# A change to a kernel

A Trainium2 kernel in raw Bass. Each change is traced through the code before it is run; then its result is given, and at the end why.

## The inputs

From the reference program:

~~~python
D_MODEL = 1024
BATCH = 1
SEQ = 256
DEPTH = 2
N_A = DEPTH // 2
N_B = DEPTH - N_A
M_HEADS = 4
M_DQK = 128
M_DV = D_MODEL // M_HEADS
M_CHUNK = 64
M_SPLITS = [M_HEADS * M_DQK, 2 * M_HEADS * M_DQK, 2 * M_HEADS * M_DQK + M_HEADS * M_DV,
            2 * M_HEADS * M_DQK + 2 * M_HEADS * M_DV, 2 * M_HEADS * M_DQK + 2 * M_HEADS * M_DV + M_HEADS]
M_IN = 2 * M_HEADS * M_DQK + 2 * M_HEADS * M_DV + 2 * M_HEADS
A_HEADS = 8
A_DH = D_MODEL // A_HEADS
ROT_DIM = A_DH // 4
ROPE_THETA = 500000.0
MOBA_BLOCK = 256
MOBA_TOPK = 3
Q_BLOCK = 128
D_FF = 2816
CONV_W = 3
EPS = 1e-6
D_CONV = 512
CONV_WIDTH = 31
N_HEADS = 8
D_HEAD_OUT = 64
D_ATTN = N_HEADS * D_HEAD_OUT
D_MIX = D_CONV + D_ATTN
Q_LORA = 256
KV_LORA = 128
N_IDX_HEADS = 8
D_IDX = 64
TOPK_MAX = 256
N_BUCKETS = 32
MAX_DISTANCE = 128
SPLIT_SIZES = (D_CONV, D_CONV, D_CONV, Q_LORA, KV_LORA, D_IDX, N_IDX_HEADS, D_ATTN)
D_IN_PROJ = sum(SPLIT_SIZES)
_drawn_inputs = setup_inputs
def setup_inputs(seed=0):
    out = dict(first_inputs(seed))
    for name, value in second_inputs(seed + 1).items():
        if name != "x":
            out[name + "_2"] = value
    return out
def setup_inputs(seed=0):
    import zlib
    import numpy as np
    out = dict(_drawn_inputs(seed))
    spreads = {}
    factors = {'kv_norm': 3.752,
     'k_norm': 4.663,
     'b_norm': 5.331,
     'b_q_norm': 4.8,
     'f_conv_b': 2.697,
     'conv_b_2': 3.037,
     'conv_ln_b_2': 4.277,
     'conv_ln_g_2': 2.87,
     'q_norm_g_2': 3.891,
     'kv_norm_g_2': 4.371,
     'g_post_2': 2.717}
    for name, (base, spread) in spreads.items():
        noise = np.random.default_rng([zlib.crc32(name.encode()), seed]).standard_normal(out[name].shape)
        drawn = base * np.exp(spread * noise) if base else spread * noise
        out[name] = __import__('jax').numpy.asarray(drawn.astype(out[name].dtype))
    for name, factor in factors.items():
        out[name] = (out[name] * factor).astype(out[name].dtype)
    return out
~~~

## The kernel

This version passes the check below. Parts that the changes do not touch are left out, as marked.

~~~python
from contextlib import ExitStack
import numpy as np
import concourse.bass as bass
from concourse import mybir
F32 = mybir.dt.float32
ALU = mybir.AluOpType
ACT = mybir.ActivationFunctionType
AX = mybir.AxisListType
P = 128
T = 256
TB = T // P
D = 1024
DC = D // P
EPS = 1e-6
M_HEADS, M_DQK, M_DV = 4, 128, 256
A_DH = 128
ROT = A_DH // 4
HALF = ROT // 2
D_FF = 2816
FF_STEPS = D_FF // 256
DEPTH = 2
D_CONV, TAPS = 512, 31
CC = D_CONV // P
IDX_HEADS, D_IDX = 8, 64
KV_LORA = 128
TOPK = 64
IDX_ORDER = ((0, 2), (1, 3), (4, 6), (5, 7), (0, 2, 4, 6), (1, 3, 5, 7))
BUCKETS, MAX_DISTANCE = 32, 128
NEG = -1e30
CAUSAL = -3.0e38
PICKED = -3.4e38
RING = 8
DIAG = P + T
COLS = {}
# ... lines 35 to 42 left out
NCOL = -(-_n // P) * P
PIECES = []
# ... lines 45 to 50 left out
NTURN = NCOL // P
CONST = {}
# ... lines 53 to 58 left out
NCONST = _n
def shape_constants():
    c = np.zeros((P, NCONST), np.float32)
    def put(name, a):
        c[:a.shape[0], CONST[name][0]:CONST[name][0] + a.shape[1]] = a
# ... lines 64 to 92 left out
def model(nc, I, out):
    with ExitStack() as ctx:
        def sb(name, shape):
            return ctx.enter_context(nc.sbuf_tensor(name, shape, F32))
        sems = {}
        def S(name):
            if name not in sems:
                sems[name] = ctx.enter_context(nc.semaphore(name))
            return sems[name]
        ring = sb("ring", [P, RING, 2048])
# ... lines 103 to 105 left out
        xg = sb("xg", [P, DC, T])
# ... lines 107 to 109 left out
        ones = sb("ones", [P, T])
# ... lines 111 to 115 left out
        sml = sb("sml", [P, 192])
        mod = sb("mod", [P, DEPTH, 24])
        cact = sb("cact", [P, 8])
        pb = [ctx.enter_context(nc.psum_tensor(f"bank{i}", [P, 512], F32)) for i in range(8)]
        def W(a, b):
            return work[:, a:b]
        def pc(name, w, at=0):
            a = CONST[name][0] + at
            return consts[:, a:a + w]
        def col(name, i):
            return cols[:, bass.ds(COLS[name][0] + i, 1)]
        def three(ap, n):
            return ap.rearrange("p (a b) -> p a b", a=n)
# ... lines 129 to 135 left out
        m_gw = W(8192, 8704).rearrange("p (k n) -> p k n", k=DC)
# ... lines 137 to 139 left out
        M_O_BANK = (7, 7, 2, 3)
        m_sqn = sq[:, 0:4, :]
        rows = W(9856, 11904)[0:36, :].rearrange("p (a t) -> p a t", a=8)
        scratch = nc.dram_tensor("bias_rows", (8, 3 * P), F32)
        gain_row = nc.dram_tensor("gain_row", (1, D), F32)
        skewed = nc.dram_tensor("bias_skewed", (8, P * (3 * P + 1)), F32)
        pstage = three(W(0, NCOL), NTURN)
        a_norm_rows = W(11776, 11904)[0:8, :]
# ... lines 148 to 167 left out
        def spaced(at, step):
            return three(W(at, at + 2 * step), 2)[:, :, 0:P]
# ... lines 170 to 209 left out
        diag = three(ms[:, 0:T], TB)
        def cut(w, c, n=256):
            return w.rearrange("(k p) n -> p k n", p=P)[:, :, c:c + n]
        def place(n):
            if n < 12:
                return n % RING
            if n < 20:
                return n % 4 + 4
            if n < 28:
                return n % 4
            if n < 36:
                return n % 4 + 4
            return (n + 4) % RING
        def slot(n):
            return ring[:, place(n), :]
# ... lines 225 to 229 left out
        t_x = [sq[:, 2 * i:2 * i + 2, :].rearrange("p a b -> p (a b)").rearrange("p (k n) -> p k n", k=4)
               for i in range(4)]
        def slot8(n):
            return slot(n).rearrange("p (k n) -> p k n", k=8)
        gain_all = slot(56)[:, 0:D]
# ... lines 235 to 240 left out
        O_VAL, O_GATE, O_GC, O_CQ, O_KV, O_GA = 0, 512, 1024, 1536, 1792, 1992
# ... lines 242 to 259 left out
        ring_count, before = [], []
# ... lines 261 to 265 left out
        def arrived(eng, n):
            eng.wait_ge(S(f"ring{place(n)}"), ring_count[n])
        def product(eng, n):
            eng.wait_ge(S("product"), n + 1)
        OUT_PARTS = (((0, 512), (512, 1024)), ((0, 512), (512, 768), (768, 1024)))
        OUT_BY_ACT = 3
        MIX_BANK = ((6, 7), (4, 5))
        IDX_BANK = (7, 0, 1, 2, 4, 6)
        VAL_BANK = (5, 3)
        O_BANK = (4, 5, 4, 0)
        X, CQ, KV, MEAN, VAR, OUT = range(6)
        def sums(l, i):
            return 4 + 4 * l + (0, 1, None, 2, 3)[i] + 1
        def sums_on_pe(l, i):
            return 4 + 5 * l + i + 1
        def logs(l, i):
            return 4 + 4 * l + (0, 1, 2, None, 3)[i] + 1
        def root_no(l, i):
            return 7 + 6 * l + (0, 1, 2, None, 3, 4)[i]
        X_BANK = (1, 2, 3, 6)
        def x_quarter(m):
            return I["x"][0].rearrange("(b p) n -> p b n", p=P)[:, :, 256 * m:256 * m + 256]
        block = ctx.enter_context(nc.Block())
        @block.sync
        def _(sp):
            def load(n):
                if before[n] is not None:
                    product(sp, before[n])
                for dst, src in loads[n]:
                    sp.dma_start(dst, src).then_inc(S(f"ring{place(n)}"), 16)
            def load_up(f, i, par, first=False):
                up = I["f_w_up"][f].rearrange("(k p) n -> p k n", p=P)
                if not first:
                    sp.wait_ge(S("up_done"), FF_STEPS * f + i - 1)
                for j, c in enumerate((i * 256, D_FF + i * 256)):
                    sp.dma_start(fring[:, par, j, :].rearrange("p (k n) -> p k n", k=8),
                                 up[:, :, bass.ds(c, 256)]).then_inc(S(f"f_up{par}"), 16)
            def load_down(f, i, par, first=False):
                down = I["f_w_down"][f].rearrange("(k p) n -> p k n", p=P)
                if not first:
                    sp.wait_ge(S("down_done"), FF_STEPS * f + i - 1)
                sp.dma_start(fring[:, par, 2, :].rearrange("p (k n) -> p k n", k=2),
                             down[:, bass.ds(2 * i, 2), :]).then_inc(S(f"f_down{par}"), 16)
            def load_ada(l, k):
                src = I["w_ada_2"][l].rearrange("(k p) n -> p k n", p=P)
                for half in range(2):
                    sp.wait_ge(S("ada_free"), 2 * (8 * l + k) + half + 1)
                    sp.dma_start(f_ada[:, half, :].unsqueeze(1),
                                 src[:, bass.ds(k, 1), 1536 * half:1536 * half + 1536])\
                        .then_inc(S(f"ada{half}"), 16)
            def ffn_loads(f):
                sp.wait_ge(S("up_done"), FF_STEPS * f + 1)
                load_up(f, 2, FF_STEPS * f % 2)
                with sp.Fori(0, 4) as j:
                    for s in range(2):
                        load_up(f, 2 * j + s + 3, (FF_STEPS * f + s + 1) % 2)
                        load_down(f, 2 * j + s + 2, (FF_STEPS * f + s) % 2)
                        load_ada(f, 2 * j + s)
                load_down(f, FF_STEPS - 1, (FF_STEPS * f + FF_STEPS - 1) % 2)
            sp.dma_start(ident, I["consts"][:, 0:P]).then_inc(S("ident_in"), 16)
            sp.dma_start(a_norm_rows, I["a_norm"].rearrange("l (c p) -> (l c) p", p=P)).then_inc(S("a_in"), 16)
            first_w = cut(I["a_w_in"][0], 0)
            for m, sem in enumerate(("first_w", "x_in1", "x_in2", "ring0")):
                sp.dma_start(slot8(0)[:, 2 * m:2 * m + 2, :], first_w[:, 2 * m:2 * m + 2, :]).then_inc(S(sem), 16)
            for n in range(1, RING):
                if n == 4:
                    sp.wait_ge(S("param_in"), 16 * len(PIECES))
                load(n)
            for i in (0, 1):
                load_up(0, i, i, True)
                load_down(0, i, i, True)
            for n in range(8, 20):
                load(n)
            sp.wait_ge(S("rows_out"), 16)
            row = 3 * P + 1
            sp.dma_start(bass.AP(skewed, 0, [[row, P], [P * row, 8], [1, 3 * P]]),
                         bass.AP(scratch, 0, [[0, P], [3 * P, 8], [1, 3 * P]])).then_inc(S("bias_skewed"), 16)
            ffn_loads(0)
            sp.wait_ge(S("up_done"), FF_STEPS)
            for n in range(20, 24):
                load(n)
            for i in (0, 1):
                load_up(1, i, 1 - i)
                load_down(1, i, 1 - i)
            for n in range(24, 36):
                load(n)
            ffn_loads(1)
            sp.wait_ge(S("up_done"), 2 * FF_STEPS)
            for n in range(36, 40):
                load(n)
            sp.wait_ge(S("bias_skewed"), 16)
            for dst, at, wide in ((biasT[:, :, 0:P], 2 * P - 1, P), (biasT[:, :, P:DIAG], P - 1, T)):
                sp.dma_start(dst, bass.AP(skewed, at, [[3 * P, P], [P * row, 8], [1, wide]])).then_inc(S("bias_in"), 16)
            sp.wait_ge(S("down_done"), 2 * FF_STEPS)
            for l in range(DEPTH):
# ... lines 361 to 365 left out
                for n in (range(40, 48) if l == 0 else range(48, 64)):
                    load(n)
            sp.wait_ge(S("gains_set"), 2)
            sp.dma_start(bass.AP(gain_row, 0, [[1, P], [P, DC]]), gains[1][1],
# ... lines 370 to 379 left out
        def _(pool):
            nc.gpsimd.memset(ones[:, :], 1.0).then_inc(S("preset"), 1)
            nc.gpsimd.memset(sml[:, 180:181], EPS).then_inc(S("preset"), 1)
            nc.gpsimd.memset(m_gw[:, :, :], 0.0).then_inc(S("preset"), 1)
            nc.gpsimd.memset(work[0:8, 12160:12288], NEG).then_inc(S("preset"), 1)
        @block.scalar
        def _(act):
            done = [0]
            def link(ins):
                done[0] = done[0] + 1
                ins.then_inc(S("act_step"), 1)
                return done[0]
            def after(n):
                act.wait_ge(S("act_step"), n)
            def tables(name):
                act.preload_act_table_set(name)
            LN_EXP, SIGMOID, SILU = "natural_log_exp_and_others", "sigmoid_and_others", "silu_and_others"
            def guess(nn, tmp, dst):
                if nn >= 1:
                    act.wait_ge(S("rstd_done"), nn)
                nc.scalar.activation(dst, tmp, ACT.Exp, scale=-0.5).then_inc(S("guess_done"), 1)
            roots_of_ms = [0]
            def root_of_ms(nn, src, tmp, dst):
                roots_of_ms[0] += 1
                act.wait_ge(S("ms_done"), roots_of_ms[0])
                if nn >= 1:
                    act.wait_ge(S("rstd_done"), nn)
                after(link(nc.scalar.activation(tmp, src, ACT.Ln)))
                guess(nn, tmp, dst)
            def root(nn, sums_done, logs_done, bank, size, at=0):
                act.wait_ge(S("ss_done"), sums_done)
                if nn >= 1:
                    act.wait_ge(S("rstd_done"), nn)
                nc.scalar.activation(lny[:, at:at + T], bank, ACT.Ln, scale=1.0 / size, bias=sml[:, 180:181])\
                    .then_inc(S("ln_done"), 1)
                act.wait_ge(S("ln_done"), logs_done)
                guess(nn, lny[:, at:at + T], rstd[:, at:at + T])
            def squares(k):
                tables(LN_EXP)
                for m in range(4):
                    act.wait_ge(S("h_ready"), 4 * k + m + 1)
                    nc.scalar.activation(sq[:, 2 * m:2 * m + 2, :], hT[:, 2 * m:2 * m + 2, :],
                                         ACT.Square).then_inc(S("sq_done"), 1)
            for m in range(4):
                act.dma_start(x_rows[:, :, 256 * m:256 * m + 256], x_quarter(m)).then_inc(S(f"x_in{m}"), 16)
            tables(LN_EXP)
            for m in range(4):
                act.wait_ge(S("xg_ready"), 2 * m + 2)
                nc.scalar.activation(hT[:, 2 * m:2 * m + 2, :], three(pb[X_BANK[m]][:, :], 2), ACT.Copy)\
                    .then_inc(S("h_ready"), 1)
            flat = {"f_conv_w0": I["f_conv_w"][0].rearrange("j (c p) -> j c p", p=P),
                    "f_conv_w1": I["f_conv_w"][1].rearrange("j (c p) -> j c p", p=P),
                    "f_conv_b0": I["f_conv_b"][0].rearrange("(c p) -> c p", p=P),
                    "f_conv_b1": I["f_conv_b"][1].rearrange("(c p) -> c p", p=P)}
            for name, first, r, m in PIECES:
                src = I[name] if name in I else flat[name]
                if name in ("kv_norm", "k_norm"):
                    src = src.rearrange("(c p) -> c p", p=P)
                elif name == "conv_w_2":
                    src = src.rearrange("l j (c p) -> (l j c) p", p=P)
                elif name in I:
                    src = src.rearrange("l (c p) -> (l c) p", p=P)
                elif "conv_w" in name:
                    src = src.rearrange("j c p -> (j c) p")
                act.dma_start(pstage[r % P:r % P + m, r // P, :], src[first:first + m, :])\
                    .then_inc(S("param_in"), 16)
            act.dma_start(consts[:, P:NCONST], I["consts"][:, P:NCONST]).then_inc(S("const_in"), 16)
            act.wait_ge(S("preset"), 3)
            w = I["a_w_in"][0].rearrange("(k p) n -> p k n", p=P)
            act.dma_start(m_gw[:, :, 0:4], w[:, :, 3072:3076]).then_inc(S("gw_in"), 16)
            act.dma_start(m_gw[:, :, 32:36], w[:, :, 3076:3080]).then_inc(S("gw_in"), 16)
            act.dma_start(sml[0:4, 160:161], I["a_b_gates"][0, 0, :].unsqueeze(1)).then_inc(S("gw_in"), 16)
            act.dma_start(sml[32:36, 160:161], I["a_b_gates"][0, 1, :].unsqueeze(1)).then_inc(S("gw_in"), 16)
            act.dma_start(sml[0:BUCKETS, 161:169], I["rel_bias_2"]).then_inc(S("const_in"), 16)
            act.dma_start(sml[:, 64:96], I["k_norm"][0:ROT].partition_broadcast(P)).then_inc(S("gbc_in"), 16)
            act.dma_start(sml[:, 96:128], I["b_q_norm"][0, 0:ROT].partition_broadcast(P)).then_inc(S("gbc_in"), 16)
            act.wait_ge(S("x_turned"), 4)
            act.wait_ge(S("h_ready"), 4)
            squares(0)
            act.wait_ge(S("params_turned"), 2)
            nc.scalar.activation(cols[:, 0:512], pb[4][:, :], ACT.Copy).then_inc(S("cols_done"), 1)
            nc.scalar.activation(cols[:, 512:NCOL], pb[5][:, 0:NCOL - 512], ACT.Copy)\
                .then_inc(S("cols_done"), 1)
            root(0, 1, 1, pb[5][:, 0:T], D)
            act.wait_ge(S("rowsT_done"), 1)
            nc.scalar.activation(work[0:8, 11904:12160], pb[6][0:8, 0:T], ACT.Copy, scale=KV_LORA ** 0.5)\
                .then_inc(S("rows_done"), 1)
            act.wait_ge(S("rows_done"), 1)
            act.wait_ge(S("preset"), 4)
            act.dma_start(scratch.ap(), work[0:8, 11904:12288]).then_inc(S("rows_out"), 16)
            act.wait_ge(S("fabs_done"), 1)
            after(link(nc.scalar.activation(rows[32:36, 2, :], rows[32:36, 1, :], ACT.Exp, scale=-1.0)))
            nc.scalar.activation(rows[32:36, 3, :], rows[32:36, 2, :], ACT.Ln, bias=1.0)\
                .then_inc(S("fln_done"), 1)
            for s in range(4):
                product(act, 4 + s)
                if s == 0:
                    act.wait_ge(S("rcol_done"), 1)
                for b in range(TB):
                    nc.scalar.activation(m_v[:, b, 256 * s:256 * s + 256], pb[(6 + s) % 8][:, 256 * b:256 * b + 256],
# ... lines 480 to 483 left out
            def decay(h):
                act.wait_ge(S("m_tmp"), h + 1)
                if h == 0:
                    act.wait_ge(S("ccol_done"), 1)
                e = m_e[h % 2]
                nc.scalar.activation(e[:, 0:T], e[:, 0:T], ACT.Exp, bias=sml[:, h:h + 1])\
                    .then_inc(S("m_exp"), 1)
                nc.scalar.activation(e[:, T:DIAG], e[:, T:DIAG], ACT.Exp, bias=sml[:, 4 + h:5 + h])\
                    .then_inc(S("m_exp"), 1)
            def numer(h):
                act.wait_ge(S("m_num_done"), h + 1)
                bank = pb[h % 2][:, :].rearrange("p (a b) -> p a b", a=2)
                nc.scalar.activation(m_num[:, 2 * h:2 * h + 2, :], bank, ACT.Copy).then_inc(S("m_num_out"), 1)
                if h >= 2:
                    act.wait_ge(S("m_sqs"), h - 1)
                nc.scalar.activation(m_sqn[:, 2 * (h % 2):2 * (h % 2) + 2, :], bank, ACT.Square)\
                    .then_inc(S("m_num_out"), 1)
# ... lines 501 to 513 left out
            def ffn(f):
                def step(g, i, par, plain=False):
# ... lines 516 to 521 left out
                    for v in range(2):
                        for c in range(2):
                            n = 22 * v + 2 * i + c
                            nc.scalar.activation(f_t[v][:, c, :], f_u[:, v, c, 0:T], ACT.Identity,
                                                 bias=col(f"f_conv_b{f}", n),
                                                 scale=col(f"f_conv_w{f}", n)).then_inc(S("tap0_done"), 1)
                    act.wait_ge(S("gate_conv"), g + 1)
                    nc.scalar.activation(f_sg.rearrange("p (a b) -> p a b", a=2), f_t[1], ACT.Silu)\
# ... lines 530 to 547 left out
            def rows_out(s):
                product(act, 16 + s)
                dst = (a_kt, a_qt, a_v)[s // 4]
                for b in range(TB):
                    c = 256 * (s % 4)
                    nc.scalar.activation(dst[:, b, c:c + 256], pb[banks[s]][:, 256 * b:256 * b + 256],
                                         ACT.Copy, scale=rcol[:, b:b + 1]).then_inc(S("tok_out"), 1)
            def head_squares(i):
                act.wait_ge(S("tok_out"), 8 * (i + 1))
                if i == 0:
                    act.wait_ge(S("rows_out"), 16)
                if i == 1:
                    act.wait_ge(S("rot_done"), 1)
                src = (a_kt, a_qt)[i]
                nc.scalar.activation(a_sq, src.rearrange("p a b -> p (a b)"), ACT.Square)\
                    .then_inc(S("hsq_done"), 1)
                root_of_ms(4 + i, sml[:, 0:16], sml[:, 16:32], sml[:, 32:48])
# ... lines 565 to 602 left out
            def values_out(n):
                if n in (3, 7):
                    rows_out(9 + (n + 1) // 4)
# ... lines 606 to 639 left out
            def layer(l):
                tables(LN_EXP)
                for m in range(4):
                    act.wait_ge(S("h_ready"), 4 * (4 + l) + m + 1)
                    nc.scalar.activation(xr[:, 2 * m + 1, 0:T], hT[:, 2 * m + 1, :], ACT.Copy,
                                         scale=gains[l][0][:, 2 * m + 1:2 * m + 2]).then_inc(S("xr_odd"), 1)
# ... lines 646 to 648 left out
                def shift(k):
                    act.wait_ge(S("xn_done"), 8 * l + k + 1)
                    nc.scalar.activation(xg[:, k, :], xg[:, k, :], ACT.Identity, bias=mod[:, l, k:k + 1])\
                        .then_inc(S("xs_done"), 1)
                def tap0(c):
                    act.wait_ge(S("glu_done"), 4 * l + c + 1)
                    if l > 0:
                        act.wait_ge(S("yn_done"), l)
                    nc.scalar.activation(b_y[:, c, :], b_a[:, c, 0:T], ACT.Identity,
                                         bias=col("conv_b_2", 4 * l + c),
                                         scale=col("conv_w_2", 124 * l + c)).then_inc(S("conv0_done"), 1)
                def tokens_out(b):
                    act.wait_ge(S("xn_done"), 8 * DEPTH)
                    for half in range(2):
                        act.wait_ge(S("h_turned"), 4)
                        nc.scalar.activation(h_tok[:, b, 512 * half:512 * half + 512], pb[4 + 2 * b + half][:, :], ACT.Copy)\
                            .then_inc(S("tokens_cp"), 1)
# ... lines 666 to 764 left out
        def _(pe):
            mm = nc.tensor.matmul
            def feat(n, bank, x, w=None, nk=DC, chunks=2, at=0, x_ready=None, last_of_slot=True):
                w = slot8(n) if w is None else w
                arrived(pe, n)
                for c in range(chunks):
                    for k in range(nk):
                        if c == 0 and x_ready is not None:
                            x_ready(k)
                        last = mm(bank[:, T * c:T * (c + 1)], w[:, k, at + P * c:at + P * (c + 1)], x[:, k, :],
                                  start=(k == 0), stop=(k == nk - 1))
                return last.then_inc(S("product"), 1) if last_of_slot else last
            def token(n, bank, x, x_ready=None):
                arrived(pe, n)
                for b in range(TB):
                    for k in range(DC):
                        if b == 0 and x_ready is not None:
                            x_ready(k)
                        last = mm(bank[:, T * b:T * (b + 1)], x[:, k, P * b:P * (b + 1)], slot8(n)[:, k, :],
                                  start=(k == 0), stop=(k == DC - 1))
                last.then_inc(S("product"), 1)
            def ss(n, bank, src=None):
                pe.wait_ge(S("sum_done"), n)
                mm(bank, ones[:, 0:P], sq[:, 0, :] if src is None else src, start=True, stop=True).then_inc(S("ss_done"), 1)
            def token_rstd(bank):
                for b in range(TB):
                    last = nc.tensor.transpose(bank[:, P * b:P * (b + 1)], rstd[:, P * b:P * (b + 1)], ident)
                last.then_inc(S("rcol_turned"), 1)
            def xg_ready(base):
                return lambda k: pe.wait_ge(S("xg_ready"), base + k + 1)
            pe.wait_ge(S("preset"), 1)
            for _ in range(4):
                mm(pb[5][:, 0:T], ones[:, 0:P], ones[:, :], start=True, stop=True)
            def turn_x(m):
                pe.wait_ge(S(f"x_in{m}"), 32 if m in (1, 2) else 16)
                for c in range(2):
                    for b in range(TB):
                        last = nc.tensor.transpose(pb[X_BANK[m]][:, T * c + P * b:T * c + P * b + P],
                                                   x_rows[:, b, P * (2 * m + c):P * (2 * m + c + 1)], ident)
                last.then_inc(S("x_turned"), 1)
            pe.wait_ge(S("ident_in"), 16)
            pe.wait_ge(S("a_in"), 16)
            nc.tensor.transpose(pb[7][:, 0:8], a_norm_rows, ident[0:8, 0:8]).then_inc(S("a_norm_turned"), 1)
            turn_x(0)
            pe.wait_ge(S("first_w"), 16)
            for k in range(DC):
                if k in (1, 3, 5):
                    turn_x(k // 2 + 1)
                if k == 6:
                    pe.wait_ge(S("ring0"), 16)
                pe.wait_ge(S("xg_ready"), k + 1)
                for c in range(2):
                    last = mm(pb[0][:, T * c:T * (c + 1)], slot8(0)[:, k, P * c:P * (c + 1)], xg[:, k, :],
                              start=(k == 0 and c == 0), stop=(k == DC - 1), skip_group_check=True)
            last.then_inc(S("product"), 1)
            pe.wait_ge(S("preset"), 2)
            pe.wait_ge(S("h_ready"), 4)
            feat(1, pb[1], xg)
            feat(2, pb[2], xg)
            pe.wait_ge(S("param_in"), 16 * len(PIECES))
            for bank, r0, r1 in ((pb[4], 0, 4), (pb[5], 4, NTURN)):
                for r in range(r0, r1):
                    last = nc.tensor.transpose(bank[:, P * (r - r0):P * (r - r0 + 1)], pstage[:, r, :], ident)
                last.then_inc(S("params_turned"), 1)
            feat(3, pb[3], xg)
            pe.wait_ge(S("cols_done"), 2)
            ss(1, pb[5][:, 0:T])
            pe.wait_ge(S("const_in"), 32)
            mm(pb[6][0:8, 0:3 * P], sml[0:BUCKETS, 161:169], pc("bucket", 3 * P)[0:BUCKETS, :],
               start=True, stop=True).then_inc(S("rowsT_done"), 1)
            pe.wait_ge(S("gw_in"), 64)
            for k in range(DC):
                last = mm(pb[4][0:64, 0:T], m_gw[:, k, :], xg[:, k, :], start=(k == 0), stop=(k == DC - 1))
            last.then_inc(S("m_gate_proj"), 1)
            pe.wait_ge(S("rstd_done"), 1)
            token_rstd(pb[5])
            pe.wait_ge(S("rows_done"), 1)
            token(4, pb[6], xg)
            token(5, pb[7], xg)
# ... lines 844 to 852 left out
            head_row = pc("head_row", 4 * P)[0:4, :]
            def spread(h, row, sem):
                last = mm(pb[4 + h // 2][:, T * (h % 2):T * (h % 2 + 1)], head_row[:, P * h:P * (h + 1)], row,
                          start=True, stop=True)
                if h % 2:
                    last.then_inc(S(sem), 1)
            spread(0, rows[0:4, 6, :], "m_spread")
            spread(1, rows[0:4, 6, :], "m_spread")
# ... lines 861 to 863 left out
            def m_scores(h):
                if h == 0:
                    pe.wait_ge(S("m_k_out"), 2)
                if h >= 2:
                    pe.wait_ge(S("m_p"), h - 1)
                bank = pb[2 + h % 2]
                mm(bank[:, 0:T], m_k[:, h, 0:P], m_q[:, h, :], start=True, stop=True)
                mm(bank[:, T:DIAG], m_k[:, h, P:T], m_q[:, h, P:T], start=True, stop=True)\
                    .then_inc(S("m_scores"), 1)
            def m_square_sum(h):
                pe.wait_ge(S("m_sqs"), h + 1)
                mm(pb[6][0:4, T:2 * T], pc("head_col", 16)[:, 4 * h:4 * h + 4], m_sqn[:, 2 * (h % 2), :],
                   start=False, stop=(h == 3), skip_group_check=True).then_inc(S("m_sums"), 1)
            m_scores(0)
            m_scores(1)
# ... lines 879 to 903 left out
            def gate_product(h, c, ks):
                for k in ks:
                    last = mm(pb[M_O_BANK[h]][:, T * c:T * (c + 1)], slot8(8 + h)[:, k, P * c:P * (c + 1)], xg[:, k, :],
                              start=(k == 0), stop=(k == DC - 1))
                return last
# ... lines 909 to 930 left out
            def turn_ada(f, m):
                if m >= 4:
                    pe.wait_ge(S("mod_red"), 6 * f + m - 3)
                for c in range(4):
                    last = nc.tensor.transpose(pb[4 + m % 4][:, P * c:P * (c + 1)],
                                               f_acc[:, P * (4 * m + c):P * (4 * m + c + 1)], ident)
                last.then_inc(S("ada_turned"), 1)
            def ffn(f, nth):
                g0 = FF_STEPS * f
                def up_plain(g, par, turn, x_ready, between):
# ... lines 941 to 951 left out
                    last.then_inc(S("up_done"), 1)
                def up(g, par, first=False):
                    pe.wait_ge(S("s_ready"), g - f)
                    val, gate = [fring[:, par, j, :].rearrange("p (k n) -> p k n", k=8) for j in range(2)]
                    for c in range(2):
# ... lines 957 to 975 left out
                        last.then_inc(S("up_chunk" if c == 0 else "up_done"), 1)
                def down(g, par, turn, first=False, end=False):
                    pe.wait_ge(S(f"f_down{par}"), 16 * turn)
                    pe.wait_ge(S("act_ready"), g + 1)
# ... lines 980 to 1094 left out
            def heads_out(ks):
                for k in ks:
                    pe.wait_ge(S("o_out"), k + 1)
                    for c in range(2):
                        last = mm(pb[0][:, T * c:T * (c + 1)], slot8(28)[:, k, P * c:P * (c + 1)], a_oT[:, k, :],
                                  start=(k == 0 and c == 0), stop=(k == DC - 1), skip_group_check=True)
                return last
# ... lines 1102 to 1107 left out
            def layer(l):
                n = 32 + 16 * l
                def turn_tokens(b, half, chunks):
                    for c in chunks:
                        last = nc.tensor.transpose(pb[4 + 2 * b + half][:, P * (c % 4):P * (c % 4) + P],
                                                   hT[:, c, P * b:P * (b + 1)], ident)
                    return last
                def glu(load, i, between):
                    x, wide = (xr, T + 1) if i == 0 else (xg, T)
                    arrived(pe, load)
# ... lines 1118 to 1145 left out
                def kv_sum():
                    pe.wait_ge(S("cq_out"), 6 * l + 6)
                    pe.wait_ge(S("cqn_done"), l + 1)
                    mm(pb[6][:, 0:T], ones[:, 0:P], sq[:, 2, :], start=True, stop=True).then_inc(S("ss_done"), 1)
                    for b in range(TB):
                        last = nc.tensor.transpose(pb[4][:, 8 * b:8 * b + 8], widx_row[64:72, P * b:P * (b + 1)],
                                                   ident[64:72, 64:72])
                    last.then_inc(S("wcol_turned"), 1)
# ... lines 1154 to 1156 left out
                if l == 1:
                    pe.wait_ge(S("tokens_cp"), 2)
                feat(n + 2, pb[4], xg, x_ready=lambda k: pe.wait_ge(S("xs_done"), 8 * l + k + 1))
                arrived(pe, n + 3)
                for at, wide in ((0, P), (P, 72)):
# ... lines 1162 to 1177 left out
                pe.wait_ge(S("wcol_done"), l + 1)
                feat(n + 6, pb[4], b_cqn, w=w_qidx, nk=2, at=0, last_of_slot=False).then_inc(S("qi_proj"), 1)
                feat(n + 6, pb[6], b_cqn, w=w_qidx, nk=2, at=256, last_of_slot=False)\
                    .then_inc(S("qi_proj"), 1)
# ... lines 1182 to 1203 left out
                def conv_gates(i):
                    m, c, half = i // 4, i // 2 % 2, i % 2
                    if i == 0:
                        arrived(pe, n + 9)
                        pe.wait_ge(S("relu_done"), 6 * l + 6)
                    if i == 4:
                        arrived(pe, n + 10)
                    for k in range(4 * half, 4 * half + 4):
                        last = mm(pb[7 - m][:, T * c:T * (c + 1)], slot8(n + 9 + m)[:, k, P * c:P * (c + 1)],
                                  xg[:, k, :], start=(k == 0), stop=(k == DC - 1))
                    if i % 4 == 3:
                        last.then_inc(S("product"), 1)
# ... lines 1216 to 1305 left out
                def turn_back(b):
                    pe.wait_ge(S("out_cp"), 2 * b + 2)
                    pe.wait_ge(S("diag_done"), b + 1)
                    for m in range(4):
                        for c in range(2):
                            at = 256 * m + P * c
                            last = mm(pb[m][:, T * c + P * b:T * c + P * b + P], b_ytok[:, b, at:at + P],
                                      diag[:, b, :], start=True, stop=True)
                        if b == 1:
                            last.then_inc(S("y_turned"), 1)
# ... lines 1316 to 1322 left out
        def _(dve):
            v = nc.vector
            done = [0, 0]
            def link(ins):
                ins.then_inc(S("dve_step"), 1)
                done[1] += 1
                return done[0] + done[1]
            def after(n):
                dve.wait_ge(S("dve_step"), n)
            def then(ins):
                after(link(ins))
            def mean_square(logs_done, bank, dst, size):
                dve.wait_ge(S("ln_done"), logs_done)
                then(v.tensor_scalar(dst, bank, -0.5 / size, -0.5 * EPS, ALU.mult, ALU.add))
            def newton(nn, a, y, t, by=None):
                dve.wait_ge(S("guess_done"), nn + 1)
                then(v.tensor_tensor(t, y, a, ALU.mult))
                then(v.tensor_tensor(t, t, y, ALU.mult))
                if by is not None:
                    then(v.tensor_tensor(y, y, by, ALU.mult))
                v.scalar_tensor_tensor(y, t, 1.5, y, ALU.add, ALU.mult).then_inc(S("rstd_done"), 1)
                dve.wait_ge(S("rstd_done"), nn + 1)
            def fold(x, n, last):
                while n > 2:
                    n //= 2
                    then(v.tensor_tensor(x[:, 0:n, :], x[:, 0:n, :], x[:, n:2 * n, :], ALU.add))
                v.tensor_tensor(x[:, 0, :], x[:, 0, :], x[:, 1, :], ALU.add).then_inc(S(last), 1)
            def gained(k, dst, name, sem, at=0, pairs=range(4)):
                for c in range(2 * pairs[0], 2 * pairs[-1] + 2):
                    if c % 2 == 0:
                        dve.wait_ge(S("h_ready"), 4 * k + c // 2 + 1)
                    v.tensor_scalar(dst[:, c, :], hT[:, c, :], col(name, at + c), None, ALU.mult)\
                        .then_inc(S(sem), 1)
            def fold_pairs(sem, base):
                for m in range(1, 4):
                    dve.wait_ge(S(sem), base + m + 1)
                    then(v.tensor_tensor(sq[:, 0:2, :], sq[:, 0:2, :], sq[:, 2 * m:2 * m + 2, :], ALU.add))
                v.tensor_tensor(sq[:, 0, :], sq[:, 0, :], sq[:, 1, :], ALU.add).then_inc(S("sum_done"), 1)
            def residual_norm(k):
                fold_pairs("sq_done", 4 * k)
            def s_forms(par, turn):
                dve.wait_ge(S(f"f_up{par}"), 32 * turn)
                val, gate = [fring[:, par, j, :].rearrange("p (k n) -> p k n", k=8) for j in range(2)]
                n = link(v.tensor_tensor(s_1[par], gate[:, 0:4], gate[:, 4:8], ALU.add))
                v.tensor_tensor(gate[:, 0:4], val[:, 0:4], gate[:, 0:4], ALU.subtract)
                after(n)
                n = link(v.tensor_tensor(s_2[par], s_1[par], val[:, 0:4], ALU.subtract))
                after(n)
                v.tensor_tensor(s_last[par], val[:, 4:8], s_2[par], ALU.subtract).then_inc(S("s_ready"), 1)
            def add_pair(m, bank):
                x = hT[:, 2 * m:2 * m + 2, :]
                v.tensor_tensor(x, x, three(bank[:, :], 2), ALU.add).then_inc(S("h_ready"), 1)
            dve.wait_ge(S("a_norm_turned"), 1)
            then(v.tensor_copy(a_norm_cols, pb[7][:, 0:8]))
            for m in range(4):
                dve.wait_ge(S("x_turned"), m + 1)
                for c in range(2):
                    v.tensor_scalar(xg[:, 2 * m + c, :], pb[X_BANK[m]][:, T * c:T * c + T],
# ... lines 1381 to 1383 left out
            then(v.tensor_copy(sml[:, 128:129], cols[:, COLS["k_norm"][0]:COLS["k_norm"][0] + 1]))
# ... lines 1385 to 1413 left out
            def m_decay(h):
                dve.wait_ge(S("m_spread"), h // 2 + 1)
                if h >= 2:
                    dve.wait_ge(S("m_p"), h - 1)
                src = pb[4 + h // 2][:, T * (h % 2):T * (h % 2 + 1)]
                e = m_e[h % 2]
                v.tensor_tensor(e[:, 0:T], src, pc("mask_st", T), ALU.add)
                v.tensor_tensor(e[:, T:DIAG], src[:, P:T], pc("mask_st", P), ALU.add).then_inc(S("m_tmp"), 1)
            def m_output_gate(h):
                product(dve, 8 + h)
                v.tensor_tensor(m_o[:, 2 * h:2 * h + 2, :], three(pb[M_O_BANK[h]][:, :], 2), rbc2, ALU.mult)\
                    .then_inc(S("m_o_scaled"), 1)
            m_decay(0)
            m_decay(1)
            def m_probs(h):
                dve.wait_ge(S("m_exp"), 2 * h + 2)
                dve.wait_ge(S("m_scores"), h + 1)
                if h >= 2:
                    dve.wait_ge(S("m_num_done"), h - 1)
                v.tensor_tensor(m_pt[h % 2], pb[2 + h % 2][:, 0:DIAG], m_e[h % 2], ALU.mult)\
                    .then_inc(S("m_p"), 1)
            def m_squares(h):
                dve.wait_ge(S("m_num_out"), 2 * h + 2)
                x = m_sqn[:, 2 * (h % 2):2 * (h % 2) + 2, :]
                v.tensor_tensor(x[:, 0, :], x[:, 0, :], x[:, 1, :], ALU.add).then_inc(S("m_sqs"), 1)
# ... lines 1439 to 1465 left out
            def m_scaled(h):
                dve.wait_ge(S("f_spread"), h // 2 + 1)
                dve.wait_ge(S("m_num_out"), 8)
                x = m_num[:, 2 * h:2 * h + 2, :]
                src = pb[4 + h // 2][:, T * (h % 2):T * (h % 2 + 1)].unsqueeze(1).broadcast_to([P, 2, T])
                return link(v.tensor_tensor(x, x, src, ALU.mult))
            def m_gated(h, scaled):
                after(scaled)
                dve.wait_ge(S("m_o_gate"), h + 1)
                for c in (2 * h, 2 * h + 1):
                    ins = v.scalar_tensor_tensor(m_y[:, c, :], m_num[:, c, :], col("a_h_norm", c), m_o[:, c, :],
                                                 ALU.mult, ALU.mult)
                ins.then_inc(S("m_y_done"), 1)
# ... lines 1479 to 1491 left out
            def modulation(l, m0, m1):
                for m in range(m0, m1):
                    dve.wait_ge(S("ada_turned"), 6 * l + m + 1)
                    v.tensor_reduce(mod[:, l, 4 * m:4 * m + 4],
                                    pb[4 + m % 4][:, :].rearrange("p (c k) -> p c k", c=4), AX.X, ALU.add)\
                        .then_inc(S("mod_red"), 1)
                if m1 < 6:
                    return
                dve.wait_ge(S("mod_red"), 6 * l + 6)
                a = COLS["b_ada_2"][0] + 24 * l
                then(v.tensor_tensor(mod[:, l, :], mod[:, l, :], cols[:, a:a + 24], ALU.add))
            def raw(l, m):
                dve.wait_ge(S("h_ready"), 4 * (4 + l) + m + 1)
                v.tensor_scalar(xr[:, 2 * m, 0:T], hT[:, 2 * m, :], gains[l][0][:, 2 * m:2 * m + 1], None, ALU.mult)\
                    .then_inc(S("xr_even"), 1)
            def layer_gains(l):
                gp, gq = gains[l]
                a = COLS["g_pre_2"][0] + 8 * l
                then(v.scalar_tensor_tensor(gp, mod[:, l, 8:16], 1.0, cols[:, a:a + 8], ALU.add, ALU.mult))
                a = COLS["g_post_2"][0] + 8 * l
                v.tensor_tensor(gq, mod[:, l, 16:24], cols[:, a:a + 8], ALU.mult).then_inc(S("gains_set"), 1)
                dve.wait_ge(S("gains_set"), l + 1)
# ... lines 1514 to 1529 left out
                def plain_out(g):
                    dve.wait_ge(S("up_done"), g + 1)
                    for q in range(2):
                        ins = v.tensor_tensor(f_u[:, q, :, 2:2 + T], three(pb[6 + q][:, :], 2), rbc2, ALU.mult)
                    ins.then_inc(S("u_ready"), 1)
# ... lines 1535 to 1593 left out
                def ada_turn(g, half):
                    return 2 + 16 * f + 2 * (g - g0 - 2) + half + 1
# ... lines 1596 to 1697 left out
            def layer(l):
# ... lines 1699 to 1703 left out
                def normed(k0, k1):
                    for k in range(k0, k1):
                        v.scalar_tensor_tensor(xg[:, k, :], hT[:, k, :], gp[:, k:k + 1], rbc, ALU.mult, ALU.mult)\
                            .then_inc(S("xn_done"), 1)
                v.memset(b_a[:, :, 0:TAPS - 1], 0.0)
                marks, done_taps = [None] * CC, [0] * CC
                def taps(channels, rounds):
                    for _ in range(rounds):
                        for c in channels:
                            tap = done_taps[c] = done_taps[c] + 1
                            if tap == 1:
                                dve.wait_ge(S("conv0_done"), CC * l + c + 1)
                            else:
                                after(marks[c])
                            marks[c] = link(v.scalar_tensor_tensor(
                                b_y[:, c, :], b_a[:, c, tap:tap + T], col("conv_w_2", 124 * l + 4 * tap + c),
                                b_y[:, c, :], ALU.mult, ALU.add))
                def glu(c):
                    dve.wait_ge(S("glu_gate"), 4 * l + c + 1)
                    v.tensor_tensor(b_a[:, c, TAPS - 1:TAPS - 1 + T], pb[2 * (c % 2)][:, 0:T], b_sg[:, c % 2, :],
                                    ALU.mult).then_inc(S("glu_done"), 1)
# ... lines 1725 to 1802 left out
                def masked_bias(m):
                    if l == 0 and m == 0:
                        dve.wait_ge(S("bias_in"), 32)
                    v.tensor_tensor(am[:, 2 * m:2 * m + 2, :], biasT[:, 2 * m:2 * m + 2, :],
                                    kmask.unsqueeze(1).broadcast_to([P, 2, DIAG]), ALU.add).then_inc(S("am_done"), 1)
                def gate_attention(pair):
                    dve.wait_ge(S("gates_out"), 2 * l + 2)
                    dve.wait_ge(S("o_done"), 8 + 4 * l + pair + 1)
                    x = y2[:, 4 + pair, :]
                    v.tensor_tensor(x, x, pb[O_BANK[pair]][:, 0:T], ALU.mult).then_inc(S("y2_attn"), 1)
# ... lines 1813 to 1872 left out
                def gained_out(b, j):
                    dve.wait_ge(S("out_sq"), 4 * l + 2 * b + j + 1)
                    v.tensor_tensor(b_ytok[:, b, 512 * j:512 * j + 512], pb[MIX_BANK[j][b]][:, :],
                                    gain_all[:, 512 * j:512 * j + 512], ALU.mult).then_inc(S("gained_out"), 1)
# ... lines 1877 to 1904 left out
                if l == 0:
                    for m in range(4):
                        dve.wait_ge(S("y_turned"), m + 1)
                        for c in range(2):
                            x = hT[:, 2 * m + c, :]
                            ins = v.scalar_tensor_tensor(x, pb[m][:, T * c:T * (c + 1)],
                                                         gq[:, 2 * m + c:2 * m + c + 1], x, ALU.mult, ALU.add)
                        ins.then_inc(S("h_ready"), 1)
                        raw(l + 1, m)
            for l in range(DEPTH):
                layer(l)
INPUTS = ["x", "a_norm", "a_w_in", "a_b_gates", "a_h_norm", "a_w_out", "kv_norm", "w_kv", "k_norm", "b_norm",
# ... lines 1917 to 1920 left out
def kernel(**inputs):
# ... lines 1922 to 1925 left out
    for name in INPUTS:
        a = np.ascontiguousarray(inputs[name])
        arrays[f"in_{name}"] = a
        handles[name] = nc.dram_tensor(f"in_{name}", a.shape, mybir.dt.from_np(a.dtype), kind="ExternalInput").ap()
    a = shape_constants()
    arrays["in_consts"] = a
    handles["consts"] = nc.dram_tensor("in_consts", a.shape, F32, kind="ExternalInput").ap()
    out = nc.dram_tensor("out", (1, T, D), F32, kind="ExternalOutput").ap()
# ... lines 1934 to 1936 left out
~~~

## The check

Each version is built for the chip and then run in the instruction-level simulator with its race detector on. The run must end, and the outputs must be finite and agree with the reference within bounds. A version can fail by a data race, a semaphore race, a deadlock, NaN or inf, wrong values, a read of memory that it has not written, or a refusal by the build. The simulator fills memory that was never written with NaN and refuses most reads of bytes that still belong to an earlier tile.

## Change 1, to the kernel above

~~~diff
--- before.py
+++ after.py
@@ -323,13 +323,35 @@
                         load_ada(f, 2 * j + s)
                 load_down(f, FF_STEPS - 1, (FF_STEPS * f + FF_STEPS - 1) % 2)
             sp.dma_start(ident, I["consts"][:, 0:P]).then_inc(S("ident_in"), 16)
-            sp.dma_start(a_norm_rows, I["a_norm"].rearrange("l (c p) -> (l c) p", p=P)).then_inc(S("a_in"), 16)
-            first_w = cut(I["a_w_in"][0], 0)
-            for m, sem in enumerate(("first_w", "x_in1", "x_in2", "ring0")):
-                sp.dma_start(slot8(0)[:, 2 * m:2 * m + 2, :], first_w[:, 2 * m:2 * m + 2, :]).then_inc(S(sem), 16)
-            for n in range(1, RING):
-                if n == 4:
-                    sp.wait_ge(S("param_in"), 16 * len(PIECES))
+            for n, sems in enumerate((("first_w", "x_in1", "x_in2", "ring0"), ("second_w", "ring1"))):
+                w, wide = cut(I["a_w_in"][0], 256 * n), DC // len(sems)
+                for m, sem in enumerate(sems):
+                    sp.dma_start(slot8(n)[:, wide * m:wide * (m + 1), :], w[:, wide * m:wide * (m + 1), :])                        .then_inc(S(sem), 16)
+            for n in (2, 3):
+                load(n)
+            sp.wait_ge(S("preset"), 3)
+            w = I["a_w_in"][0].rearrange("(k p) n -> p k n", p=P)
+            sp.dma_start(m_gw[:, :, 0:4], w[:, :, 3072:3076]).then_inc(S("gw_in"), 16)
+            sp.dma_start(m_gw[:, :, 32:36], w[:, :, 3076:3080]).then_inc(S("gw_in"), 16)
+            sp.dma_start(sml[0:4, 160:161], I["a_b_gates"][0, 0, :].unsqueeze(1)).then_inc(S("gw_in"), 16)
+            sp.dma_start(sml[32:36, 160:161], I["a_b_gates"][0, 1, :].unsqueeze(1)).then_inc(S("gw_in"), 16)
+            flat = {"f_conv_w0": I["f_conv_w"][0].rearrange("j (c p) -> j c p", p=P),
+                    "f_conv_w1": I["f_conv_w"][1].rearrange("j (c p) -> j c p", p=P),
+                    "f_conv_b0": I["f_conv_b"][0].rearrange("(c p) -> c p", p=P),
+                    "f_conv_b1": I["f_conv_b"][1].rearrange("(c p) -> c p", p=P)}
+            for name, first, r, m in PIECES:
+                src = I[name] if name in I else flat[name]
+                if name in ("kv_norm", "k_norm"):
+                    src = src.rearrange("(c p) -> c p", p=P)
+                elif name == "conv_w_2":
+                    src = src.rearrange("l j (c p) -> (l j c) p", p=P)
+                elif name in I:
+                    src = src.rearrange("l (c p) -> (l c) p", p=P)
+                elif "conv_w" in name:
+                    src = src.rearrange("j c p -> (j c) p")
+                sp.dma_start(pstage[r % P:r % P + m, r // P, :], src[first:first + m, :])\
+                    .then_inc(S("param_in"), 16)
+            for n in range(4, RING):
                 load(n)
             for i in (0, 1):
                 load_up(0, i, i, True)
@@ -422,40 +444,20 @@
                                          ACT.Square).then_inc(S("sq_done"), 1)
             for m in range(4):
                 act.dma_start(x_rows[:, :, 256 * m:256 * m + 256], x_quarter(m)).then_inc(S(f"x_in{m}"), 16)
+                if m == 0:
+                    act.dma_start(a_norm_rows, I["a_norm"].rearrange("l (c p) -> (l c) p", p=P)).then_inc(S("a_in"), 16)
             tables(LN_EXP)
             for m in range(4):
                 act.wait_ge(S("xg_ready"), 2 * m + 2)
                 nc.scalar.activation(hT[:, 2 * m:2 * m + 2, :], three(pb[X_BANK[m]][:, :], 2), ACT.Copy)\
                     .then_inc(S("h_ready"), 1)
-            flat = {"f_conv_w0": I["f_conv_w"][0].rearrange("j (c p) -> j c p", p=P),
-                    "f_conv_w1": I["f_conv_w"][1].rearrange("j (c p) -> j c p", p=P),
-                    "f_conv_b0": I["f_conv_b"][0].rearrange("(c p) -> c p", p=P),
-                    "f_conv_b1": I["f_conv_b"][1].rearrange("(c p) -> c p", p=P)}
-            for name, first, r, m in PIECES:
-                src = I[name] if name in I else flat[name]
-                if name in ("kv_norm", "k_norm"):
-                    src = src.rearrange("(c p) -> c p", p=P)
-                elif name == "conv_w_2":
-                    src = src.rearrange("l j (c p) -> (l j c) p", p=P)
-                elif name in I:
-                    src = src.rearrange("l (c p) -> (l c) p", p=P)
-                elif "conv_w" in name:
-                    src = src.rearrange("j c p -> (j c) p")
-                act.dma_start(pstage[r % P:r % P + m, r // P, :], src[first:first + m, :])\
-                    .then_inc(S("param_in"), 16)
+            act.wait_ge(S("x_turned"), 4)
+            act.wait_ge(S("h_ready"), 4)
+            squares(0)
             act.dma_start(consts[:, P:NCONST], I["consts"][:, P:NCONST]).then_inc(S("const_in"), 16)
-            act.wait_ge(S("preset"), 3)
-            w = I["a_w_in"][0].rearrange("(k p) n -> p k n", p=P)
-            act.dma_start(m_gw[:, :, 0:4], w[:, :, 3072:3076]).then_inc(S("gw_in"), 16)
-            act.dma_start(m_gw[:, :, 32:36], w[:, :, 3076:3080]).then_inc(S("gw_in"), 16)
-            act.dma_start(sml[0:4, 160:161], I["a_b_gates"][0, 0, :].unsqueeze(1)).then_inc(S("gw_in"), 16)
-            act.dma_start(sml[32:36, 160:161], I["a_b_gates"][0, 1, :].unsqueeze(1)).then_inc(S("gw_in"), 16)
             act.dma_start(sml[0:BUCKETS, 161:169], I["rel_bias_2"]).then_inc(S("const_in"), 16)
             act.dma_start(sml[:, 64:96], I["k_norm"][0:ROT].partition_broadcast(P)).then_inc(S("gbc_in"), 16)
             act.dma_start(sml[:, 96:128], I["b_q_norm"][0, 0:ROT].partition_broadcast(P)).then_inc(S("gbc_in"), 16)
-            act.wait_ge(S("x_turned"), 4)
-            act.wait_ge(S("h_ready"), 4)
-            squares(0)
             act.wait_ge(S("params_turned"), 2)
             nc.scalar.activation(cols[:, 0:512], pb[4][:, :], ACT.Copy).then_inc(S("cols_done"), 1)
             nc.scalar.activation(cols[:, 512:NCOL], pb[5][:, 0:NCOL - 512], ACT.Copy)\
@@ -793,8 +795,9 @@
             def xg_ready(base):
                 return lambda k: pe.wait_ge(S("xg_ready"), base + k + 1)
             pe.wait_ge(S("preset"), 1)
-            for _ in range(4):
-                mm(pb[5][:, 0:T], ones[:, 0:P], ones[:, :], start=True, stop=True)
+            def idle(n):
+                for _ in range(n):
+                    mm(pb[5][:, 0:T], ones[:, 0:P], ones[:, :], start=True, stop=True)
             def turn_x(m):
                 pe.wait_ge(S(f"x_in{m}"), 32 if m in (1, 2) else 16)
                 for c in range(2):
@@ -802,10 +805,12 @@
                         last = nc.tensor.transpose(pb[X_BANK[m]][:, T * c + P * b:T * c + P * b + P],
                                                    x_rows[:, b, P * (2 * m + c):P * (2 * m + c + 1)], ident)
                 last.then_inc(S("x_turned"), 1)
+            idle(4)
             pe.wait_ge(S("ident_in"), 16)
+            turn_x(0)
             pe.wait_ge(S("a_in"), 16)
             nc.tensor.transpose(pb[7][:, 0:8], a_norm_rows, ident[0:8, 0:8]).then_inc(S("a_norm_turned"), 1)
-            turn_x(0)
+            idle(2)
             pe.wait_ge(S("first_w"), 16)
             for k in range(DC):
                 if k in (1, 3, 5):
@@ -818,8 +823,15 @@
                               start=(k == 0 and c == 0), stop=(k == DC - 1), skip_group_check=True)
             last.then_inc(S("product"), 1)
             pe.wait_ge(S("preset"), 2)
+            pe.wait_ge(S("h_ready"), 1)
+            for k in range(DC):
+                if k % 4 == 0:
+                    pe.wait_ge(S(("second_w", "ring1")[k // 4]), 16)
+                for c in range(2):
+                    last = mm(pb[1][:, T * c:T * (c + 1)], slot8(1)[:, k, P * c:P * (c + 1)], xg[:, k, :],
+                              start=(k == 0 and c == 0), stop=(k == DC - 1), skip_group_check=True)
+            last.then_inc(S("product"), 1)
             pe.wait_ge(S("h_ready"), 4)
-            feat(1, pb[1], xg)
             feat(2, pb[2], xg)
             pe.wait_ge(S("param_in"), 16 * len(PIECES))
             for bank, r0, r1 in ((pb[4], 0, 4), (pb[5], 4, NTURN)):
~~~

### Trace

1. The hunks in order.
- SP, start: the `a_norm_rows` load leaves this queue. `slot8(1)` is now loaded in two halves on `second_w` and `ring1`. `load(2)` and `load(3)` follow, then a `preset` wait, the four `gw_in` loads (`m_gw`, `sml` column 160), the `pstage` loads (`param_in`), and `load(4)` to `load(7)`. The wait on `param_in` before `load(4)` goes.
- ACT: gains the `a_norm_rows` load after x quarter 0. It loses the `pstage` and gate loads and the wait `preset >= 3`. `squares(0)` moves ahead of the `consts`, `rel_bias_2` and gain-row loads.
- PE, start: `idle(4)` on `pb[5]`, `turn_x(0)` before the transpose into `pb[7]`, then `idle(2)`.
- PE, product 1: `feat(1, pb[1], xg)` becomes a k-outer loop waiting on `h_ready >= 1`, `second_w` and `ring1`; the wait `h_ready >= 4` now follows it.

2. Weight pieces. For n=0, `wide` = 8//4 = 2: k pairs 0-1, 2-3, 4-5 and 6-7 on `first_w`, `x_in1`, `x_in2`, `ring0`, the same as before. For n=1, `wide` = 8//2 = 4: k 0-3 on `second_w`, k 4-7 on `ring1`. PE waits `("second_w", "ring1")[k // 4]` at k=0 and k=4, each for 16, and each semaphore has exactly one 16 by then. Slot 8 onwards can return to place 1 only later. Since `x_in1` gets 16 from x and 16 from weights, its wait for 32 is still the full sum.

3. Does the count on `ring1` still agree with `ring_count`? The removed `load(1)` added 16 per entry of `loads[1]`; the new code adds 16. The table is left out. The slot holds 8x256 columns, which one `cut` fills, and slot 0 already has one 16 on `ring0`. Queries occupy columns 0 to 511, so columns 256 to 511 are the natural content of slot 1. No printed line contradicts either.

4. Product 1 into `pb[1]`. `X_BANK[0]` is 1, so x quarter 0 was transposed there. Could the matmul overwrite it too early, with only `h_ready >= 1`? ACT's first copy waits `xg_ready >= 2`, so DVE has read both halves of `pb[1]`; the copy reads the bank and raises `h_ready` to 1. PE then writes. The later ACT copies read banks 2, 3 and 6, not bank 1. Only ACT raises `h_ready` at this stage. The moving operand `xg` is complete, because product 0 waited `xg_ready >= k + 1` up to 8. Products into `pb[2]` and later still follow `h_ready >= 4`.

5. Accumulation flags. `start` is set only for k=0, c=0. The Trainium skill's PSUM page states that a first matmul clears the written bits of the whole bank in its quadrants, and that a later one without the flag overwrites where the bit is clear. So k=0, c=1 overwrites columns 256 to 511, and k=1 to 7 add in both halves. c=1 does not clear c=0. The result equals the former c-outer sum.

6. PE start. `idle` writes `pb[5][:, 0:T]`, whose first consumer is the parameter transpose into `pb[5]`, also by PE. `turn_x(0)` waits `x_in0` 16 and writes bank 1. The norm transpose waits `a_in` 16 and writes bank 7, while DVE waits `a_norm_turned` first and then `x_turned`. PE waits for no DVE result between them, so no cycle arises. `idle(2)` runs in bank 5 while DVE reads bank 7 or bank 1: different banks.

7. The removed ACT wait `preset >= 3`. Who now orders ACT's read of `sml[:, 180:181]` in `root(0, ...)` after the Pool memset? That root waits `ss_done >= 1`; PE raises it in `ss(1, ...)`, after `pe.wait_ge(S("preset"), 2)`. Pool's second memset is that increment, so the order holds through PE. `m_gw` is zeroed by the third memset; SP waits 3 before the two column loads; PE waits `gw_in >= 64`, the sum of four loads. The scratch row still waits `preset >= 4` on ACT.

8. The loads left on ACT. `const_in` still gets two 16s and PE waits for 32 before `rowsT`. `m_decay` reads the mask after `m_spread`, which PE raises later than that wait. `gbc_in` still gets 32 from the same queue. Delaying them behind `squares(0)` holds nothing up in a cycle: `squares(0)` needs `h_ready` 1 to 4, from x alone.

9. `pstage` on SP. Formerly ACT issued these after its four copies, so after all x transposes; now SP issues them after `preset >= 3` only. Could `pstage` = `W(0, NCOL)` cover bytes of `x_rows`, which PE may still be reading? The same question holds for ring slots 4-7 and the `fring` loads, since the lost `param_in` wait ordered them after x as well. The definition of `x_rows` is left out. A printed line points elsewhere: ACT waits `x_turned >= 4` immediately before `squares(0)`, which writes `sq`, and `sq` has 8x256 = 2048 columns, the size of `x_rows` (2x1024). That wait fits an alias with `sq`, and it is kept. It is an inference, so this point stays partly open.

10. Other bytes of the moved loads. `pstage` columns lie below 1024 (`cols` is drained as 512 from bank 4 and NCOL - 512 from bank 5), clear of `m_gw` at 8192 and `a_norm_rows` at 11776. PE waits `param_in` for all pieces before its transposes. `sml` column 160 is apart from 180, 161-169 and 64-127. Every source expression is moved unchanged, and `flat` is redefined in the SP function. The line with spaces before `.then_inc` is still one valid expression.

11. Deadlock. SP's new wait depends on Pool memsets, which wait for nothing. PE's wait for `param_in` is fed by SP loads with no PE dependence; `load(2)` to `load(7)` are first uses of their places. ACT's `params_turned` comes after that on PE. No cycle is found.

12. Weighing. The early write into `pstage` and slots 4-7 is the riskiest new access; what closes it is the kept `act.wait_ge(S("x_turned"), 4)` ahead of the `sq` write, which places `x_rows` away from those buffers with good probability. If that placement is wrong, the first failure would be a data race. The early `pb[1]` write is closed by `h_ready >= 1`. The forecast is a pass.

Verdict before the run: it passes the check (chance of passing: 77 in 100).

### Result

The version passed the check. It also gave the right result on a Trainium2 chip.

## Why change 1 passed

A near version failed with a semaphore race:

~~~text
SemaphoreRace: PE (I-1607) waits for semaphore $101 first_w >= 16, which can be met by SP (I-53) (incremented it to 16) and also by SP (I-57) (incremented it to 32): on hardware the wait may pass after either.
~~~

From that version to this one:

~~~diff
--- before.py
+++ after.py
@@ -324,8 +324,8 @@
                 load_down(f, FF_STEPS - 1, (FF_STEPS * f + FF_STEPS - 1) % 2)
             sp.dma_start(ident, I["consts"][:, 0:P]).then_inc(S("ident_in"), 16)
-            for n in (0, 1):
-                w = cut(I["a_w_in"][0], 256 * n)
-                for m, sem in enumerate(("first_w", "x_in1", "x_in2", f"ring{n}")):
-                    sp.dma_start(slot8(n)[:, 2 * m:2 * m + 2, :], w[:, 2 * m:2 * m + 2, :]).then_inc(S(sem), 16)
+            for n, sems in enumerate((("first_w", "x_in1", "x_in2", "ring0"), ("second_w", "ring1"))):
+                w, wide = cut(I["a_w_in"][0], 256 * n), DC // len(sems)
+                for m, sem in enumerate(sems):
+                    sp.dma_start(slot8(n)[:, wide * m:wide * (m + 1), :], w[:, wide * m:wide * (m + 1), :])                        .then_inc(S(sem), 16)
             for n in (2, 3):
                 load(n)
@@ -826,7 +826,6 @@
             pe.wait_ge(S("h_ready"), 1)
             for k in range(DC):
-                if k % 2 == 0:
-                    sem, landed_parts = (("first_w", 32), ("x_in1", 48), ("x_in2", 48), ("ring1", 16))[k // 2]
-                    pe.wait_ge(S(sem), landed_parts)
+                if k % 4 == 0:
+                    pe.wait_ge(S(("second_w", "ring1")[k // 4]), 16)
                 for c in range(2):
                     last = mm(pb[1][:, T * c:T * (c + 1)], slot8(1)[:, k, P * c:P * (c + 1)], xg[:, k, :],
~~~

The version holds because the loads of slot 1 raise no semaphore on which product 0 waits. Slot 0's pieces raise `first_w`, `x_in1`, `x_in2` and `ring0`; slot 1's halves raise `second_w` and `ring1`. PE's wait `pe.wait_ge(S(("second_w", "ring1")[k // 4]), 16)` can be met only by the half that it needs.

The near version raised `first_w` twice from SP, once per slot. The message says that PE's wait for `first_w >= 16`, the one before product 0, can be met by I-53 or by I-57. Between the two loads SP waited neither for PE nor for the first load to land, so the second load could finish the count for the first. The message names only `first_w`; `x_in1` and `x_in2` were reused too, with `48` as the wanted sum. The rule comes from the message, and the Trainium skill's DMA page agrees: queue order does not give completion order, and two transfers in flight on one semaphore can satisfy a wait before the first has landed.

In the passing version `x_in1` and `x_in2` still collect two loads each, but PE waits for the full 32, so no partial count can pass. The early write to `pb[1]` is ordered by `h_ready >= 1`, after ACT's copy and DVE's read.

The trace in hindsight. The forecast was right. Step 2 decided it: one 16 on `second_w`, one on `ring1`, and a full-sum wait on `x_in1`. It did not say that sharing `first_w` would have been a semaphore race.

Step 8 is false in "`squares(0)` needs `h_ready` 1 to 4, from x alone". DVE first waits for `a_norm_turned`, so `h_ready` also hangs on `a_in` and `ident_in`. From its second count on it hangs on weight pieces too, since `turn_x(1)` to `turn_x(3)` stand after PE's `first_w` wait and `x_in1` and `x_in2` need 32. No cycle follows, since ACT issues the `a_norm_rows` load before that, and SP issues `ident` and these weight pieces before its first wait.

Steps 3 and 9 rested on left-out lines: `loads[1]`, `ring_count` and the place of `x_rows`. The pass settles both doubts for the checker: the `ring1` count agrees and no race on `x_rows` was reported.

To carry over. When one weight load is split into pieces or a second load is waited on by parts, check that no semaphore with a partial-count wait is raised again by a later transfer that is ordered neither after that wait nor after the increments that the wait counts. A wait for the full sum of all increments is sound.
